# A change to a kernel

A Trainium2 kernel in Tile. Each change is traced through the code before it is run; then its result is given, and at the end why.

## The inputs

From the reference program:

~~~python
D_MODEL = 1024
BATCH = 1
SEQ = 1024
DEPTH = 1
PLE_DIM = 256
HEAD_DIM = 64
RWKV_HEADS = 8
RWKV_DIM = RWKV_HEADS * HEAD_DIM
DECAY_LORA = 64
ICLR_LORA = 64
GATE_LORA = 128
GN_EPS = 64e-5
ATTN_GROUPS = ((128, 1), (512, 4), (2048, 16))
HEADS_PER_GROUP = 4
ATTN_HEADS = HEADS_PER_GROUP * len(ATTN_GROUPS)
ATTN_DIM = ATTN_HEADS * HEAD_DIM
ATTN_OUT_DIM = HEADS_PER_GROUP * HEAD_DIM
BAND_BLOCK = 128
ROPE_THETA = 10000.0
NEG_INF = -1e30
D_FF = 2816
RMS_EPS = 1e-6
N_BRANCHES = 2
RWKV_COLS = 3 * RWKV_DIM + DECAY_LORA + ICLR_LORA + GATE_LORA
ATTN_COLS = 3 * ATTN_DIM
GATE_COLS = N_BRANCHES * D_MODEL
IN_COLS = RWKV_COLS + ATTN_COLS + GATE_COLS
kernel_name = 'hybrid_rwkv7_dilated_attn_macaron_block'
_first_inputs = setup_inputs
_narrow_inputs = setup_inputs
~~~

The reference program's inputs, by name, type and shape:

~~~text
x: float32 [1, 1024, 1024]
p: float32 [1, 1, 1024, 256]
positions: int32 [1, 1024]
ffn1_norm: float32 [1, 1024]
ffn1_w_gate: float32 [1, 1024, 2816]
ffn1_w_up: float32 [1, 1024, 2816]
ffn1_w_down: float32 [1, 2816, 1024]
mix_norm: float32 [1, 1024]
w_in: float32 [1, 1024, 6144]
rwkv_mu: float32 [1, 1792]
rwkv_w0: float32 [1, 512]
rwkv_w2: float32 [1, 64, 512]
rwkv_a0: float32 [1, 512]
rwkv_a2: float32 [1, 64, 512]
rwkv_g2: float32 [1, 128, 512]
rwkv_k_k: float32 [1, 512]
rwkv_k_a: float32 [1, 512]
rwkv_r_k: float32 [1, 8, 64]
rwkv_gn_w: float32 [1, 512]
rwkv_gn_b: float32 [1, 512]
q_norm: float32 [1, 64]
k_norm: float32 [1, 64]
w_br_rwkv: float32 [1, 512, 1024]
w_br_attn: float32 [1, 256, 1024]
w_out: float32 [1, 1024, 1024]
ffn2_norm: float32 [1, 1024]
ffn2_w_gate: float32 [1, 1024, 2816]
ffn2_w_up: float32 [1, 1024, 2816]
ffn2_w_down: float32 [1, 2816, 1024]
ple_norm: float32 [1, 1024]
ple_w_gate: float32 [1, 1024, 1024]
ple_w_proj: float32 [1, 256, 1024]
~~~

## The kernel

This version passes the check below. Parts that the changes do not touch are left out, as marked.

~~~python
from contextlib import ExitStack
import numpy as np
import concourse.bass as bass
import concourse.tile as tile
from concourse import mybir
from concourse._compat import with_exitstack
F32 = mybir.dt.float32
F32R = mybir.dt.float32r
I32 = mybir.dt.int32
AF = mybir.ActivationFunctionType
ALU = mybir.AluOpType
AX = mybir.AxisListType
PSUM = bass.MemoryType.PSUM
DRAM = bass.MemoryType.DRAM
P = 128
# ... lines 16 to 18 left out
KB = 8
FF = 2816
NFB = FF // P
HALF = 512
# ... lines 23 to 84 left out
def weave(streams, until, burst=0.9):
# ... lines 86 to 92 left out
    while streams and not until():
# ... lines 94 to 97 left out
        dense = [e for e in ok if e[0] == "F"]
        small_ok = [e for e in ok if e[0] != "F"]
# ... lines 100 to 121 left out
        if r[0]:
            hist.append((now, now + r[0], 1.0 if pick[0] == "F" else r[3] if len(r) > 3 else 0.3))
# ... lines 124 to 126 left out
        if pick[0] == "F":
# ... lines 128 to 131 left out
class K:
    def __init__(self, ctx, tc, a):
# ... lines 134 to 136 left out
        self.wp = ctx.enter_context(self.pool("wp"))
        self.dp = ctx.enter_context(tc.tile_pool(name="dp", bufs=1, space=DRAM))
# ... lines 139 to 146 left out
    def t(self, pool, shape, tag, dt=F32, bufs=None):
        kw = {} if bufs is None else {"bufs": bufs}
        return pool.tile(shape, dt, tag=tag, name=self.nm(tag), **kw)
# ... lines 150 to 184 left out
    def split(self, dst, src, lo_eng=None, hi_scale=None):
        nc = self.nc
        nc.scalar.activation(dst[:, 0], src, AF.Copy)
        (lo_eng or nc.vector).tensor_tensor(out=dst[:, 1], in0=src, in1=dst[:, 0].bitcast(F32), op=ALU.subtract)
    def wchunk(self, src, kdim, pool=None, tag="wsp", bufs=3):
# ... lines 190 to 193 left out
        sp = self.t(pool or self.wp, [P, 2, 1024], tag, dt=F32R, bufs=bufs)
        self.split(sp[:, :, :n], st[:, :n], lo_eng=nc.gpsimd)
# ... lines 196 to 201 left out
    def norm_sq(self, x, i, sp, junk=None):
# ... lines 203 to 218 left out
    def form(self, F, n, q):
        if n in F:
            return F[n][q]
        hp, fb = F["pools"]
        pool, tag = {1: (fb, "f1%d"), 2: (hp, "h%d0"), 3: (hp, "h%d1"), 4: (hp, "h%d0"), 5: (hp, "h%d1"), 6: (fb, "f6%d"),
                     7: (fb, "f7%d")}[n]
        F[n] = [self.t(pool, [P, 2, HALF], tag % (b + (4 if n in (4, 5) else 0)), dt=F32R) for b in range(4)]
        return F[n][q]
    def f32_slot(self, F, tag, shape):
        return self.t(F["pools"][1], shape, tag)
    def xnorm(self, x, hf, ss, sp, out):
# ... lines 230 to 233 left out
        for i in range(4):
# ... lines 235 to 239 left out
            xn.append(xt)
# ... lines 241 to 247 left out
    def forms_0(self, F, xn, gcol, nq, pp):
        V, A = self.nc.vector, self.nc.scalar
        F["B21"] = [self.f32_slot(F, f"f6{2 + q2}", [P, 2, HALF]) for q2 in range(2)]
        for q in range(4):
# ... lines 252 to 254 left out
            f = self.form(F, 2, q)
# ... lines 256 to 258 left out
            b21 = F["B21"][q // 2][:, q % 2]
# ... lines 260 to 263 left out
            self.split(self.form(F, 4, q), t)
            yield
    def forms_1(self, F, xn, gcol, fw, sp, pp):
        V, A, G = self.nc.vector, self.nc.scalar, self.nc.gpsimd
        b12, b11, b22, b21 = [], [], [], F["B21"]
        for q2 in range(2):
            b11.append(self.t(sp, [P, 2, HALF], "act", bufs=3))
            for q in range(2):
                f = F[2][2 * q2 + q]
                G.tensor_tensor(out=b11[q2][:, q], in0=f[:, 0].bitcast(F32), in1=f[:, 1].bitcast(F32), op=ALU.add)
        for q in range(4):
            g1, g2 = self.col(gcol, q), self.col(gcol, 4 + q)
            if q % 2 == 0:
                b12.append(self.t(self.wp, [P, 1024], "wst", bufs=2).rearrange("p (q f) -> p q f", q=2))
                b22.append(self.f32_slot(F, f"f6{q // 2}", [P, 2, HALF]))
# ... lines 279 to 284 left out
        def put(n, op, l, r):
            nonlocal flip
            for q2 in range(2):
# ... lines 288 to 292 left out
                for q in range(2):
                    flip = not flip
                    self.split(self.form(F, n, 2 * q2 + q), t[:, q], lo_eng=V if flip else G)
# ... lines 296 to 305 left out
    def st_raw(self, w, p, wr):
        R = self.t(wr, [P, 4, HALF], "wr", bufs=2)
# ... lines 308 to 331 left out
    def st_pre_ops(self, Rs, nq):
        G = self.nc.gpsimd
        out = []
        for R, tag in zip(Rs, ("nta", "ntb")):
# ... lines 336 to 338 left out
            self.split(X[:, :, 0], R[:, 3], lo_eng=G)
            self.split(X[:, :, 1], t, lo_eng=G)
            out.append({4: (X, 0), 2: (X, 1)})
        return out
    def ffn_up(self, wg, wu, F, R0, ops0, wr, nq, fw, sp, pp, actD, wd, forms):
        nc = self.nc
        V, A, G = nc.vector, nc.scalar, nc.gpsimd
# ... lines 346 to 348 left out
        def state(w, acts):
            s = S()
            s.gate, s.act, s.done, s.first = w == 0, acts, {}, acts is None
            return s
        def use(s, f, ts, v, eng):
            a = s.act[f][:, ts]
            if s.gate:
# ... lines 356 to 362 left out
        def mul(s, n, op):
# ... lines 364 to 366 left out
            self.st_mm(ps, op[n], F[n], True, True)
            return ps
        def mul_new(n2):
            items = []
            for s, n, op in n2:
                s.done[n] = self.gbank() if n == 2 else bank(n)
                items.append((s.done[n], op[n], F[n]))
            self.st_mm_new(items)
        def temp(s, tag):
            if not s.gate:
# ... lines 377 to 386 left out
        def M1(s, op):
# ... lines 388 to 390 left out
            E = V if s.first else G
# ... lines 392 to 429 left out
        def both(n):
            X = self.st_slot()
            if n == 3:
                for c in range(2):
                    self.split(X[:, :, c], R0[c][:, 0], lo_eng=G)
            else:
# ... lines 436 to 438 left out
                self.split(X, t, lo_eng=G)
# ... lines 440 to 458 left out
        def raw(i):
            if i < len(ms):
                p, w = ms[i]
                R[2 * p + w] = self.st_raw((wg, wu)[w], p, wr)
        def x3(r):
            X = self.st_slot()
            self.split(X, r[:, 0:4:3], lo_eng=G)
            return {3: (X, 0), 4: (X, 1)}
        def x4(r):
# ... lines 468 to 470 left out
            self.split(X[:, :, 0], t, lo_eng=G)
            return {1: (X, 0)}
        def x1(r):
# ... lines 474 to 476 left out
            self.split(X, t, lo_eng=G)
            return {5: (X, 0), 2: (X, 1)}
        def x2(r):
# ... lines 480 to 482 left out
            self.split(X, t, lo_eng=G)
# ... lines 484 to 492 left out
        for i, (p, w) in enumerate(ms):
            nop = {}
            nr = R.get(2 * p + w + 1)
            def nxt(f):
                if nr is not None:
                    nop.update(f(nr))
                elif f in (x3, x1):
                    step = 0 if f is x3 else 1
                    last[2][step] = self.down_forms0(last, step, F["pools"][0], nq)
# ... lines 502 to 517 left out
            if i == len(ms) - 2:
                last = self.down_first(actD, wd, wr)
# ... lines 520 to 523 left out
    def down_first(self, actD, wd, wr):
        b, a = (self.t(wr, [P, 4, HALF], "wr", bufs=2) for _ in range(2))
# ... lines 526 to 528 left out
    def down_aform(self, hp, n=None):
        self.nform = self.nform + 1 if n is None else n
        return self.t(hp, [P, 2, HALF], f"h{self.nform % 8}0", dt=F32R)
    def down_forms_53(self, hp, s, a, b, fives):
        V = self.nc.vector
        W = self.st_slot()
        V.tensor_tensor(out=s, in0=a[0], in1=a[1], op=ALU.add)
        X5, X3 = self.down_aform(hp, fives), self.down_aform(hp)
        self.split(X5, s)
        self.split(X3, a[0])
        V.tensor_tensor(out=b[0], in0=b[0], in1=b[1], op=ALU.subtract)
        self.split(W, b[2], lo_eng=self.nc.gpsimd)
        return {5: (X5, W[:, :, 1]), 3: (X3, W[:, :, 0])}
    def down_forms0(self, first, p, hp, nq):
        b, a, _ = first
        return self.down_forms_53(hp, self.t(nq, [P, HALF], ("nta", "ntb")[p]), (a[:, 2 * p], a[:, 2 * p + 1]),
                                  (b[:, 2 * p], b[:, 2 * p + 1], b[:, 2 * p:2 * p + 2]), 4 if p == 0 else None)
    def ffn_down(self, x, load_x, actD, wd, wr, hp, sp, pp, gcol, first, hT, hook, preload):
        nc = self.nc
        V, A, G = nc.vector, nc.scalar, nc.gpsimd
# ... lines 549 to 553 left out
        def load_a(th, par, t):
            m = 2 if (th, par) == (1, 1) else 4
            n = min(m, NP - m * t)
            if m == 2:
                d = self.t(hp, [P, 2, HALF], f"h{t}1")
            else:
                d = self.t(sp, [P, 4, HALF], "a2" if th != par else "a1", bufs=3)
            o = 2 * m * t + par
            nc.sync.dma_start(d[:, :n], actD[o:o + 2 * n - 1:2, :, th * HALF:(th + 1) * HALF].rearrange("c p f -> p c f"))
            for q in range(n):
                aa[th, par, m * t + q] = d[:, q]
        def load_b(g, b):
            p0 = per[g] * b
            n = min(per[g], NP - p0)
            R = self.t(wr, [P, 4, HALF], "wr", bufs=2)
# ... lines 569 to 577 left out
            if g == 1:
                W = self.t(self.wp, [P, 1024], "wst", bufs=2).rearrange("p (q n) -> p q n", q=2)
# ... lines 580 to 599 left out
        def add(eng, out, l, r, op=ALU.add):
            eng.tensor_tensor(out=out, in0=l, in1=r, op=op)
        def forms(g, p):
            a11, a12, a21, a22 = (aa.get((th, par, p)) for th in range(2) for par in range(2))
            b = bb[p]
            ws = lambda: self.t(sp, [P, HALF], "ws", bufs=2)
            if g == 0:
                return self.down_forms_53(hp, ws(), (a11, a12), b, None)
            W = self.st_slot()
            if g == 1:
                s = ws()
                add(V, s, a11, a22)
                X1, X4 = self.down_aform(hp), self.down_aform(hp)
                self.split(X1, s)
                self.split(X4, a22)
                add(V, b[0], b[0], b[3], ALU.subtract)
                add(V, b[1], b[1], b[3])
                self.split(W, b[2], lo_eng=G)
# ... lines 618 to 629 left out
            self.split(W[:, :, 0], s)
            self.split(W[:, :, 1], t, lo_eng=G)
# ... lines 632 to 634 left out
        def drain(n, i, ps):
            for th, c, sg in dest[n]:
                xs = x[4 * th + i][:, c * HALF:(c + 1) * HALF]
# ... lines 638 to 656 left out
        for s, (g, p) in enumerate(steps):
# ... lines 658 to 673 left out
            if g == 3:
                if p == 0:
                    xt = [self.t(hp, [P, D], f"h{6 + q}1") for q in range(2)] + [self.t(sp, [P, D], f"x{q}n") for q in "ab"]
                    xn = self.xnorm(x, 0, self.ss, sp, lambda i: xt[i])
                elif 2 <= p < 10:
                    hT[p - 2][0] = self.half(hp, p - 2, 0)
# ... lines 680 to 684 left out
    def rwkv(self, hT, sp, pp, filler):
# ... lines 686 to 709 left out
        def zblock(blk, W, hf, dst):
            ps = self.gbank()
            for kb in range(KB):
                self.mm3(ps, (W[:, 0, kb], W[:, 1, kb]), self.hs(hT, kb, hf * HALF, HALF), kb == 0, kb == KB - 1)
                if kb < KB - 1:
# ... lines 715 to 729 left out
        def zw(blk):
            return self.wchunk(w_in[:, blk * P:(blk + 1) * P].rearrange("(k p) n -> p k n", p=P), KB)
# ... lines 732 to 737 left out
        for hf in range(2):
# ... lines 739 to 753 left out
        def zstage(u):
# ... lines 755 to 761 left out
            for x in (1, 0, 2):
                W = zw(4 * x + hb)
# ... lines 764 to 790 left out
        weave([["B", sb()], ["C", sc()], ["A", sa()], ["F", sz()]] + filler, lambda: ("c", len(units) - 1) in done, BURST)
        return yT
    def wkv_a(self, env, hb, hf, u):
        nc = self.nc
        V, A, G, PE = nc.vector, nc.scalar, nc.gpsimd, nc.tensor
        ident = self.ident
        sp, pp, c = env["sp"], env["pp"], env["c"]
        lora, wl, hw0, ka2, rki, smask = (env[n] for n in ("lora", "wl", "hw0", "ka2", "rki", "smask"))
        fs = slice(hb * P, (hb + 1) * P)
        hsl = slice(hf * HALF, (hf + 1) * HALF)
# ... lines 801 to 804 left out
        PE.matmul(ps, lhsT=wl[0:64, fs], rhs=lora[0:64, hsl], start=True, stop=True)
        PE.matmul(ps2, lhsT=wl[64:128, fs], rhs=lora[64:128, hsl], start=True, stop=True)
        sg = self.t(sp, [P, 8, 65], "sg")
        G.memset(sg[:, :, 0:1], 0.0)
# ... lines 809 to 831 left out
        G.tensor_tensor(out=k, in0=k, in1=f, op=ALU.mult)
# ... lines 833 to 846 left out
        G.tensor_tensor(out=QR[:, :, 2:4], in0=p2(r), in1=Pe2[:, :, :, 1:65], op=ALU.mult)
# ... lines 848 to 882 left out
        at = self.t(sp, [64, 16, 16], "at")
# ... lines 884 to 889 left out
        G.memset(XT, 0.0)
        G.memset(XT.rearrange("p a b -> p (a b)")[:, 0:256:17], 1.0)
# ... lines 892 to 911 left out
        G.tensor_tensor(out=rk, in0=r, in1=k, op=ALU.mult)
# ... lines 913 to 938 left out
        G.memset(TT, 0.0)
# ... lines 940 to 945 left out
    def wkv_b(self, env, hb, hf, u):
        nc = self.nc
        V, A, G, PE = nc.vector, nc.scalar, nc.gpsimd, nc.tensor
        ident = self.ident
        sp, pp = env["sp"], env["pp"]
# ... lines 951 to 954 left out
        hsl = slice(hf * HALF, (hf + 1) * HALF)
# ... lines 956 to 1020 left out
        G.memset(N1[:, :, 16:32], 0.0)
# ... lines 1022 to 1041 left out
        if hf == 0:
            G.memset(S[:, 0], 0.0)
# ... lines 1044 to 1076 left out
    def wkv_c(self, env, hb, hf, u):
        nc = self.nc
        V, A, G, PE = nc.vector, nc.scalar, nc.gpsimd, nc.tensor
        ident = self.ident
        sp, pp = env["sp"], env["pp"]
# ... lines 1082 to 1085 left out
        hsl = slice(hf * HALF, (hf + 1) * HALF)
        vr = (slice(0, 64), slice(64, 128))
        gs = self.t(sp, [P, HALF], "gsl", bufs=1)
        nc.sync.dma_start(gs.rearrange("p (i f) -> p i f", i=4), gD[hsl, fs].rearrange("(i p) f -> p i f", p=P))
# ... lines 1090 to 1112 left out
        G.tensor_tensor(out=i4(yc), in0=i4(yc), in1=gn[:, 0:1].to_broadcast([P, 4, P]), op=ALU.mult)
        G.tensor_tensor(out=i4(yc), in0=i4(yc), in1=gn[:, 1:2].to_broadcast([P, 4, P]), op=ALU.add)
        for e in range(2):
            G.tensor_tensor(out=hs_(sq)[vr[e]], in0=UV[vr[e], :, e].rearrange("p i (h s) -> p i h s", h=2),
                            in1=bc(bon)[vr[e]], op=ALU.mult)
        G.tensor_tensor(out=yc, in0=yc, in1=sq, op=ALU.add)
# ... lines 1119 to 1125 left out
        nc.sync.dma_start(yT[hb, :, hsl], yo)
        yield 0.43, 0
    def gate_w(self, b, *to):
        c0 = GATE0 + b * P
        return self.wchunk(self.a["w_in"][:, c0:c0 + P].rearrange("(k p) n -> p k n", p=P), KB, *to)
    def gate(self, hT, W, b, hf, gD, st, more):
        ps = self.gbank()
        for kb in range(KB):
            self.mm3(ps, (W[:, 0, kb], W[:, 1, kb]), self.hs(hT, kb, hf * HALF, HALF), kb == 0, kb == KB - 1)
            if kb < KB - 1:
# ... lines 1136 to 1139 left out
    def gates(self, hT, sp, gD, blocks):
        for b in blocks:
            W = self.gate_w(b)
            for hf in range(2):
                st = self.t(sp, [P, HALF], "gst2", bufs=2)
                yield from self.gate(hT, W, b, hf, gD, st, hf == 0)
    def rope(self, sp, ta, tb):
        nc, a = self.nc, self.a
        V, A = nc.vector, nc.scalar
# ... lines 1149 to 1199 left out
    def qkv_tile(self, hT, W, tok, dst, more):
        ps = self.gbank(256)
        for kb in range(KB):
# ... lines 1203 to 1205 left out
            self.mm3(ps, (t[:, 0, tk], t[:, 1, tk]), (w[:, 0, kb % 4], w[:, 1, kb % 4]), kb == 0, kb == KB - 1)
            if kb % 2 and kb < KB - 1:
# ... lines 1208 to 1210 left out
    def qkv_first(self, hT, sp, rawD):
        for x in range(3):
            W = self.qkv_weights(0, x)
# ... lines 1214 to 1218 left out
    def qkv_gemm(self, hT, sp, sp1, env, vD):
        done = env["done"]
        for g in range(1, NG):
            for x in range(2):
                yield lambda: g == 1 and x == 0 or ("post", g - 1 + x, 1 - x, 1) in done
                W = self.qkv_weights(g, x)
# ... lines 1225 to 1231 left out
            W = self.qkv_weights(g, 2)
            if g == 1:
                vt = env["v"][g] = self.t(sp1, [P, NT, 256], "vt", bufs=2)
# ... lines 1235 to 1243 left out
            if g == 2:
                yield lambda: ("core", 0) in done
                vt = env["v"][g] = self.t(sp1, [P, NT, 256], "vt", bufs=2)
# ... lines 1247 to 1250 left out
    def qk_post(self, sp, sp1, pp, rawD, env):
        nc = self.nc
        V, A, G, PE = nc.vector, nc.scalar, nc.gpsimd, nc.tensor
        done = env["done"]
        for g in range(NG):
            yield lambda: g < 2 or ("core", g - 2) in done
            tr = [self.t(sp, [P, 2, T], f"qkT{qk}", bufs=2) for qk in range(2)]
            for n in range(4):
                qk, hf = (n % 2, n // 2) if g == 0 else (n // 2, n % 2)
                Ct, St = self.rt[qk]
                if g == 0:
                    raw = self.t(sp1, [P, T], f"ot{n % 2}").rearrange("p (i h d) -> p i h d", i=4, h=4)
# ... lines 1263 to 1273 left out
                G.tensor_tensor(out=t1, in0=raw, in1=bc(Ct, 0, 64), op=ALU.mult)
# ... lines 1275 to 1304 left out
    def unperm(self, dst, src, g, b):
        A = self.nc.scalar
# ... lines 1307 to 1316 left out
    def attn_core(self, sp, sp1, pp, cm, oD, stD, env):
        nc = self.nc
        V, A, G, PE = nc.vector, nc.scalar, nc.gpsimd, nc.tensor
        done = env["done"]
        for g in range(NG):
# ... lines 1322 to 1352 left out
            for j in range(NT):
# ... lines 1354 to 1363 left out
                yield 0.86 * nk, 0
                if j + 1 < NT:
                    if j == 3:
                        yield lambda: have(1)
                    scores(j + 1)
                    yield 0.43 * nks[j + 1], 0.3
                yield lambda: g == 0 or ("v", g, j) in done
                vt = env["v"][g]
                if j % 4 == 0:
                    po = [self.t(pp, [P, 4, P], "po", bufs=2) for _ in range(2)]
                for pr in range(2):
                    for h in range(2):
                        for kt in range(nk):
                            PE.matmul(po[pr][64 * h:64 * h + 64, j % 4],
                                      lhsT=vt[:, k0 // P + kt, (2 * pr + h) * 64:(2 * pr + h) * 64 + 64],
                                      rhs=PT[:, kt, 2 * pr + h], start=(kt == 0), stop=(kt == nk - 1))
                if j == 3:
                    ot = [self.t(sp1, [P, T], f"ot{pr}") for pr in range(2)]
                if j % 4 == 3:
                    for pr in range(2):
                        self.unperm(ot[pr], po[pr].rearrange("p j f -> p (j f)"), g, j // 4)
                yield 0.43 * nk, 1.0
            for pr in range(2):
                nc.sync.dma_start(oD[g, pr], ot[pr])
            for w in range(2):
                row = self.t(sp, [P, 4, 2 * P], "S", bufs=2)[0:4].rearrange("p h f -> p (h f)")
                for b in range(2):
                    pt = self.t(pp, [P, 4, P], "pt", bufs=2)
                    for q in range(4):
                        PE.transpose(pt[0:4, q], st[:, w, 4 * b + q], self.ident)
                    self.unperm(row, pt[0:4].rearrange("p j f -> p (j f)"), g, b)
                nc.sync.dma_start(stD[2 * g + w], row)
                yield 1.7, 0
            done.add(("core", g))
    def attn_combine(self, sp, oD, stD, fD, dst, out):
        nc = self.nc
        V, A, G = nc.vector, nc.scalar, nc.gpsimd
        ml = self.t(sp, [32, 6, P], "ml")
        nc.sync.dma_start(ml, stD.rearrange("w h (j f) -> (h j) w f", f=P))
        os_ = {}
        def load_o(hf, pr):
            o = os_[hf, pr] = self.t(sp, [P, 3, HALF], "ob", bufs=2)
            nc.sync.dma_start(o, oD[:, pr, :, hf * HALF:(hf + 1) * HALF].rearrange("g p f -> p g f"))
        load_o(0, 0)
        load_o(0, 1)
        m = [ml[:, 2 * g] for g in range(3)]
        l = [ml[:, 2 * g + 1] for g in range(3)]
        M = self.t(sp, [32, P], "cM")
        V.tensor_tensor(out=M, in0=m[0], in1=m[1], op=ALU.max)
        V.tensor_tensor(out=M, in0=M, in1=m[2], op=ALU.max)
        e = self.t(sp, [32, 3, P], "ce")
        for g in range(3):
            V.tensor_tensor(out=e[:, g], in0=m[g], in1=M, op=ALU.subtract)
        A.activation(e, e, AF.Exp)
        den = self.t(sp, [32, 3, P], "cden")
        for g in range(3):
            V.tensor_tensor(out=den[:, g], in0=e[:, g], in1=l[g], op=ALU.mult)
        V.tensor_tensor(out=M, in0=den[:, 0], in1=den[:, 1], op=ALU.add)
        V.tensor_tensor(out=M, in0=M, in1=den[:, 2], op=ALU.add)
        V.reciprocal(M, M)
        V.tensor_tensor(out=e, in0=e, in1=M[:, None].to_broadcast([32, 3, P]), op=ALU.mult)
        nc.sync.dma_start(fD.rearrange("g h (j f) -> (h j) g f", f=P), e)
        yield 0, 10
        for hf in range(2):
            hsl = slice(hf * HALF, (hf + 1) * HALF)
            for pr in range(2):
                if hf:
                    load_o(hf, pr)
                fb = self.t(sp, [P, 3, HALF], "fb", bufs=2)
                for h in range(2):
                    nc.sync.dma_start(fb[64 * h:64 * h + 64], fD[:, 2 * pr + h, hsl].partition_broadcast(64))
                o = os_[hf, pr]
                V.tensor_tensor(out=o[:, 0:2], in0=o[:, 0:2], in1=fb[:, 0:2], op=ALU.mult)
                G.tensor_tensor(out=o[:, 2], in0=o[:, 2], in1=fb[:, 2], op=ALU.mult)
                V.tensor_tensor(out=o[:, 0], in0=o[:, 0], in1=o[:, 1], op=ALU.add)
                V.tensor_tensor(out=o[:, 0], in0=o[:, 0], in1=o[:, 2], op=ALU.add)
                self.split(dst[pr][:, :, hsl], o[:, 0])
                yield 0, 4
            out["ya", hf] = True
    def branch_r(self, h2, yT, gateD, mx, out, ready):
# ... lines 1444 to 1450 stand in the diff
            nc.sync.dma_start(st, yT[hb])
            yr.append([self.half(h2, hb, hf) for hf in range(2)])
            for hf in range(2):
# ... lines 1454 to 1461 stand in the diff
                nc.sync.dma_start(th, gateD[b, :, hf * HALF:(hf + 1) * HALF])
                ps = self.gbank()
                for kb in range(4):
                    self.mm3(ps, (w[:, 0, kb], w[:, 1, kb]), self.hs(yr, kb, hf * HALF, HALF), kb == 0, kb == 3)
                    if kb < 3:
                        yield 0.65, 0, True
                nc.vector.scalar_tensor_tensor(out=rp[b // 2][hf][:, b % 2], in0=th, scalar=1.0, in1=ps, op0=ALU.add,
# ... lines 1469 to 1475 stand in the diff
        mT = out["mT"] = [[None, None] for _ in range(KB)]
        wa = [self.wchunk(a["w_br_attn"][:, q * 512:(q + 1) * 512].rearrange("(k p) n -> p k n", p=P), 2)
              for q in range(2)]
        for hf in range(2):
# ... lines 1480 to 1495 stand in the diff
        out["merged"] = True
    def half(self, h2, b, hf):
        return self.t(h2, [P, 2, HALF], f"h{b}{hf}", dt=F32R)
    def wcol(self, w, n, q, *to):
        return self.wchunk(w[q * 256:(q + 1) * 256, n * HALF:(n + 1) * HALF].rearrange("(k p) n -> p k n", p=P), 2, *to)
    def out_proj(self, mT, x, W, sp, pp, ready):
        nc = self.nc
        w_out = self.a["w_out"]
        W = [W, []]
        for n in range(2):
            ns = slice(n * HALF, (n + 1) * HALF)
            for i in range(NT):
                ps = self.t(pp, [P, HALF], "dn", bufs=3)
                for kb in range(KB):
                    w = W[n][kb // 2][:, :, kb % 2]
                    self.mm3(ps, self.hs(mT, kb, i * P, P), (w[:, 0], w[:, 1]), kb == 0, kb == KB - 1)
                nc.vector.scalar_tensor_tensor(out=x[i][:, ns], in0=ps, scalar=0.5, in1=x[i][:, ns], op0=ALU.mult,
                                               op1=ALU.add)
                if n == 0 and 1 <= i < 4:
                    W[1].append(self.wcol(w_out, 1, i - 1))
                elif n == 0 and i == NT - 1:
                    W[1].append(self.wcol(w_out, 1, 3, sp, "wo", 4))
                if n == 1:
                    ready(i)
    def ple_proj(self, sp, pp):
        nc, a = self.nc, self.a
        ppD = self.t(self.dp, [T, D], "ppD")
        pn = []
        for hf in range(2):
            t = self.t(sp, [P, 4, 256], "pn", bufs=2)
            nc.sync.dma_start(t, a["p"][hf * HALF:(hf + 1) * HALF].rearrange("(i p) f -> p i f", p=P))
            pn.append(t)
        Wp = [self.wchunk(a["ple_w_proj"][:, n * HALF:(n + 1) * HALF].rearrange("(k p) n -> p k n", p=P), 2)
              for n in range(2)]
        pT = self.t(sp, [P, 2, 2, T], "pT", dt=F32R)
        for hf in range(2):
            for kb in range(2):
                ps = self.t(pp, [P, HALF], "tr", bufs=3)
                for i in range(4):
                    nc.tensor.transpose(ps[:, i * P:(i + 1) * P], pn[hf][:, i, kb * P:(kb + 1) * P], self.ident)
                self.split(pT[:, kb, :, hf * HALF:(hf + 1) * HALF], ps)
        yield ppD
        for i in range(NT):
            ts_ = slice(i * P, (i + 1) * P)
            st = self.t(sp, [P, D], "pst", bufs=2)
            for n in range(2):
                ps = self.t(pp, [P, HALF], "dn", bufs=3)
                for kb in range(2):
                    self.mm3(ps, (pT[:, kb, 0, ts_], pT[:, kb, 1, ts_]), (Wp[n][:, 0, kb], Wp[n][:, 1, kb]), kb == 0, kb == 1)
                if n:
                    nc.vector.tensor_copy(st[:, n * HALF:(n + 1) * HALF], ps)
                else:
                    nc.scalar.activation(st[:, n * HALF:(n + 1) * HALF], ps, AF.Copy)
            nc.scalar.dma_start(ppD[ts_], st)
            if i >= 3:
                yield
    def ple(self, hT, x, ppD, out, W, xn, hp, wr, sp, pp):
        nc = self.nc
        V, A = nc.vector, nc.scalar
        W = {0: W}
        for n in range(2):
            ns = slice(n * HALF, (n + 1) * HALF)
            for i in range(NT):
                ts_ = slice(i * P, (i + 1) * P)
                pw = self.t(sp, [P, HALF], "x%sn" % "ab"[i % 2])
                nc.scalar.dma_start(pw, ppD[ts_, ns])
                ps = self.t(pp, [P, HALF], "dn", bufs=6)
                for kb in range(KB):
                    if n == 0 and i == 3:
                        hT[kb][1] = self.half(hp, kb, 1)
                        self.norm_kb(xn, kb, PC_NP, hT[kb][1], self.gbank())
                    w = W[n][kb // 2][:, :, kb % 2]
                    self.mm3(ps, self.hs(hT, kb, i * P, P), (w[:, 0], w[:, 1]), kb == 0, kb == KB - 1)
                sg = self.t(sp, [P, HALF], "ws", bufs=2)
                A.activation(sg, ps, AF.Sigmoid)
                V.tensor_tensor(out=sg, in0=sg, in1=pw, op=ALU.mult)
                V.tensor_tensor(out=sg, in0=sg, in1=x[i][:, ns], op=ALU.add)
                nc.sync.dma_start(out[ts_, ns], sg)
                if n == 0 and i == 2:
                    W[1] = [self.wcol(self.a["ple_w_gate"], 1, q, *((wr, "wr", 2) if q == 3 else ())) for q in range(4)]
    def mixer(self, hT, D_, gates0, hp, mx):
        nc = self.nc
        done = set()
        gates = self.gates(hT, mx, D_["gate"], range(gates0, 16))
        def fill():
            yield from take(gates, max(NFIRST - gates0, 0) * 16)
            yield from self.qkv_first(hT, mx, D_["raw"])
            done.add("raw0")
            yield from gates
            done.add("gates")
        filler = [["F", fill()]]
        with self.pool("rsp") as sp, self.pool("rpp", space=PSUM) as pp:
            D_["y"] = self.rwkv(hT, sp, pp, filler)
        with self.pool("as1") as sp1, self.pool("as2", side="right") as sp, self.pool("app", space=PSUM) as pp:
            cm = self.consts(sp, "cst_a")
            self.rt = []
            for qk in range(2):
                tt = [self.t(sp, [P, NT, 64], f"rope{qk}{w}") for w in range(2)]
                for w in range(2):
                    nc.scalar.dma_start(tt[w], self.ropeD[qk, w])
                self.rt.append(tt)
            env = dict(done=done, raw={}, qk={}, v={}, mx=mx)
            weave(filler, lambda: "raw0" in done)
            vt = self.t(sp1, [P, NT, 256], "vt", bufs=2)
            nc.scalar.dma_start(vt, D_["raw"][2])
            env["v"][0] = vt
            out = {}
            br = ["F", self.branch_r(hp, D_["y"], D_["gate"], mx, out, lambda: "gemm" in done and "gates" in done)]
            weave([["B", self.attn_core(sp, sp1, pp, cm, D_["o"], D_["st"], env)],
                   ["C", self.qk_post(sp, sp1, pp, D_["raw"], env)],
# ... lines 1606 to 1616 stand in the diff
    nc = tc.nc
    k = K(ctx, tc, a)
    k.setup()
    xD = [k.t(k.dp, [T, D], f"xD{q}") for q in range(2)]
    actD = [k.t(k.dp, [NFB, P, T], f"actD{q}") for q in range(2)]
    def x_slots(fb):
        return [k.t(fb, [P, D], f"f7{i}") for i in range(4)] + [k.t(fb, [P, D], f"f1{i}") for i in range(4)]
    def rows(i):
        return slice(i * P, (i + 1) * P)
    wrs, nqs, ops = ExitStack(), ExitStack(), ExitStack()
    wr = wrs.enter_context(k.pool("wr"))
    hps = ExitStack()
    hp = hps.enter_context(k.pool("hp", side="right"))
    with k.pool("fb", side="right") as fb, k.pool("f1p", space=PSUM) as pp, k.pool("nq") as nq:
        F = {"pools": (hp, fb)}
        x = x_slots(fb)
        wg, wu = a["ffn1_w_gate"], a["ffn1_w_up"]
        with k.pool("p0") as sp:
            pg = k.ple_proj(sp, pp)
            ppD = next(pg)
            for i in range(NT):
                nc.sync.dma_start(x[i], a["x"][rows(i)])
            k.setup_params(sp, pp)
            for i in range(4):
                k.norm_sq(x, i, nq)
            s0 = k.ss
            next(pg, None)
            R0 = [k.st_raw(w, 0, wr) for w in (wg, wu)]
            xn = k.xnorm(x, 0, s0, nq, lambda i: x[i])
            for i in range(4, NT):
                k.norm_sq(x, i, nq)
            xn1 = k.xnorm(x, 1, k.ss, nq, lambda i: x[4 + i])
            for _ in k.forms_0(F, xn, PC_N1, nq, pp):
                next(pg, None)
            ops0 = k.st_pre_ops(R0, nq)
            run_all(pg)
        with k.pool("fw") as fw, k.pool("fu") as sp:
            raws = k.ffn_up(wg, wu, F, R0, ops0, wr, nq, fw, sp, pp, actD[0], a["ffn1_w_down"], k.forms_1(F, xn1, PC_N1, fw, sp, pp))
    D_ = {n: k.t(k.dp, s, n) for n, s in (
        ("gate", [16, P, T]), ("raw", [3, P, NT, 256]), ("o", [NG, 2, P, T]), ("st", [2 * NG, 4, T]), ("f", [NG, 4, T]), ("v", [T, 256]))}
    hT = [[None, None] for _ in range(KB)]
    with k.pool("fd") as sp, k.pool("f1q", space=PSUM) as pp:
        x = [k.t(sp, [P, D], f"x{i}") for i in range(NT)]
        W = []
        def load_x(r):
            for i in r:
                nc.sync.dma_start(x[i], a["x"][rows(i)])
        rope = k.rope(sp, k.t(sp, [P, D], "xan"), k.t(sp, [P, D], "xbn"))
        def hook(g, p):
            if g < 2:
                run_all(take(rope, 1))
        def preload(p):
            if p in (5, 6, 9):
                W.append(k.gate_w(len(W), sp, "a2" if p == 6 else "a1", 3))
        xn = k.ffn_down(x, load_x, actD[0], a["ffn1_w_down"], wr, hp, sp, pp, PC_NM, raws, hT, hook, preload)
        gate = lambda b, hf: k.gate(hT, W[b], b, hf, D_["gate"], k.t(sp, [P, HALF], "ws", bufs=2), False)
        run_all(gate(0, 0))
        run_all(gate(1, 0))
        last = gate(2, 0)
        for kb in range(KB):
            hT[kb][1] = k.half(hp, kb, 1)
            k.norm_kb(xn, kb, PC_NM, hT[kb][1], k.t(pp, [P, HALF], "dn", bufs=6))
            next(last)
        run_all(last)
        for b in range(3):
            run_all(gate(b, 1))
        for i in range(NT):
            nc.sync.dma_start(xD[0][rows(i)], x[i])
    wrs.close()
    with k.pool("mx", side="right") as mx:
        out_, br = k.mixer(hT, D_, 3, hp, mx)
# ... lines 1688 to 1694 stand in the diff
        pp = up.enter_context(k.pool("f2p", space=PSUM))
        F = {"pools": (hp, fb)}
        x = x_slots(fb)
        for i in range(NT):
            nc.sync.dma_start(x[i], xD[0][rows(i)])
        st = {}
        def ready(i):
            k.norm_sq(x, i, nq)
            st[i // 4] = k.ss
            nc.scalar.dma_start(xD[1][rows(i)], x[i])
            if i == 3:
                st["R"] = [k.st_raw(w, 0, wr) for w in (wg, wu)]
            if i == 3:
                def slot(i):
                    if i < 2:
                        return k.t(fb, [P, D], f"f6{i}")
                    return k.t(k.wp, [P, D], "wst", bufs=2)
                xn = k.xnorm(x, 0, st[0], nq, slot)
                st["f"] = k.forms_0(F, xn, PC_N2, nq, pp)
            if 5 <= i < 7:
                next(st["f"])
            if i == 7:
                st["xn"] = k.xnorm(x, 1, st[1], nq, lambda i: k.t(fb, [P, D], f"f7{i}"))
                run_all(st["f"])
                st["ops"] = k.st_pre_ops(st["R"], nq)
        k.out_proj(mT, x, out_["W"], op, pp, ready)
        ops.close()
        with k.pool("fw2") as fw, k.pool("fu2") as sp:
            raws = k.ffn_up(wg, wu, F, st["R"], st["ops"], wr, nq, fw, sp, pp, actD[1], a["ffn2_w_down"], k.forms_1(F, st["xn"], PC_N2, fw, sp, pp))
    nqs.close()
    with k.pool("fd2") as sp, k.pool("f2q", space=PSUM) as pp:
        x = [k.t(sp, [P, D], f"x{i}") for i in range(NT)]
        hT = [[None, None] for _ in range(KB)]
        W = []
        def load_x(r):
            for i in r:
                nc.sync.dma_start(x[i], xD[1][rows(i)])
        def preload(p):
            if p in (5, 6, 9, 10):
                W.append(k.wcol(a["ple_w_gate"], 0, len(W), sp, "a1" if p % 4 == 1 else "a2", 3))
        xn = k.ffn_down(x, load_x, actD[1], a["ffn2_w_down"], wr, hp, sp, pp, PC_NP, raws, hT, lambda g, p: None, preload)
        k.ple(hT, x, ppD, out, W, xn, hp, wr, sp, pp)
    wrs.close()
    hps.close()
_SHAPES = {
    "x": (T, D), "p": (T, 256), "positions": (T,),
    "ffn1_norm": (D,), "ffn1_w_gate": (D, FF), "ffn1_w_up": (D, FF), "ffn1_w_down": (FF, D),
    "mix_norm": (D,), "w_in": (D, 6144),
    "rwkv_mu": (RWKV_COLS,), "rwkv_w0": (RW,), "rwkv_w2": (64, RW), "rwkv_a0": (RW,), "rwkv_a2": (64, RW),
    "rwkv_g2": (128, RW), "rwkv_k_k": (RW,), "rwkv_k_a": (RW,), "rwkv_r_k": (RW,), "rwkv_gn_w": (RW,),
    "rwkv_gn_b": (RW,), "q_norm": (64,), "k_norm": (64,),
    "w_br_rwkv": (RW, D), "w_br_attn": (256, D), "w_out": (D, D),
    "ffn2_norm": (D,), "ffn2_w_gate": (D, FF), "ffn2_w_up": (D, FF), "ffn2_w_down": (FF, D),
    "ple_norm": (D,), "ple_w_gate": (D, D), "ple_w_proj": (256, D),
}
def kernel(**inputs):
    import concourse.bacc as bacc
    from concourse.bass_utils import run_bass_kernel_spmd
    nc = bacc.Bacc("TRN2", target_bir_lowering=False, num_devices=1)
    arrays, a = {}, {}
    for name, shape in _SHAPES.items():
        arrays[name] = np.ascontiguousarray(np.asarray(inputs[name]).reshape(shape))
    arrays.update(CONST)
    for name, v in arrays.items():
        a[name] = nc.dram_tensor(name, v.shape, mybir.dt.from_np(v.dtype), kind="ExternalInput").ap()
    out = nc.dram_tensor("out", (T, D), F32, kind="ExternalOutput").ap()
    with tile.TileContext(nc) as tc:
        kernel_body(tc, a, out)
    r = run_bass_kernel_spmd(nc, [arrays], core_ids=[0])
    return np.asarray(r.results[0]["out"]).reshape(1, T, D)
~~~

## The check

Each version is built for the chip and then run in the instruction-level simulator with its race detector on. The run must end, and the outputs must be finite and agree with the reference within bounds. A version can fail by a data race, a semaphore race, a deadlock, NaN or inf, wrong values, a read of memory that it has not written, or a refusal by the build. The simulator fills memory that was never written with NaN and refuses most reads of bytes that still belong to an earlier tile. Tile gives a tile its slot at its first write; tiles of one tag take their slots in the order in which the code first writes them, while other ready work may be reordered; a deadlock over slots is found when the kernel is built.

## Change 1, to the kernel above

~~~diff
--- before.py
+++ after.py
@@ -1444,7 +1444,7 @@
         nc, a = self.nc, self.a
         yield ready
         wc = lambda q: self.wchunk(a["w_br_rwkv"][:, q * 256:(q + 1) * 256].rearrange("(k p) n -> p k n", p=P), 4)
-        W = [wc(0)]
+        W = [wc(q) for q in range(3)]
         yr = []
         for hb in range(4):
             st = self.t(self.wp, [P, T], "wst", bufs=2)
@@ -1454,8 +1454,8 @@
                 self.split(yr[hb][hf], st[:, hf * HALF:(hf + 1) * HALF])
         rp = out["rp"] = [[self.t(h2, [P, 2, HALF], f"h{4 + q}{hf}") for hf in range(2)] for q in range(4)]
         for b in range(KB):
-            if b % 2 == 0 and b < 6:
-                W.append(wc(b // 2 + 1))
+            if b == 2:
+                W.append(wc(3))
             w = W[b // 2][:, :, :, (b % 2) * P:(b % 2) * P + P]
             for hf in range(2):
                 th = self.t(mx, [P, HALF], "gst2", bufs=2)
@@ -1469,7 +1469,7 @@
                                                op1=ALU.mult)
                 yield 0.65, 0
         out["br"] = True
-    def merge_a(self, ya, h2, gateD, sp, out, op):
+    def merge_a(self, ya, h2, gateD, wr, out, op):
         nc, a = self.nc, self.a
         V, G = nc.vector, nc.gpsimd
         out["W"] = []
@@ -1480,16 +1480,20 @@
             hsl = slice(hf * HALF, (hf + 1) * HALF)
             yield lambda: ("ya", hf) in out and "br" in out
             for b in range(KB):
-                th = self.t(sp, [P, HALF], "tha", bufs=2)
-                nc.sync.dma_start(th, gateD[8 + b, :, hsl])
+                if b % 4 == 0:
+                    ths = self.t(wr, [P, 4, HALF], "wr", bufs=2)
+                    nc.sync.dma_start(ths, gateD[8 + b:12 + b, :, hsl].rearrange("c p f -> p c f"))
+                th = ths[:, b % 4]
                 pa = self.gbank()
                 for kb in range(2):
                     w = wa[b // 4][:, :, kb, (b % 4) * P:(b % 4) * P + P]
                     self.mm3(pa, (w[:, 0], w[:, 1]), (ya[kb][:, 0, hsl], ya[kb][:, 1, hsl]), kb == 0, kb == 1)
                 V.scalar_tensor_tensor(out=th, in0=th, scalar=1.0, in1=pa, op0=ALU.add, op1=ALU.mult)
-                G.tensor_tensor(out=th, in0=th, in1=out["rp"][b // 2][hf][:, b % 2], op=ALU.add)
+                rp = out["rp"][b // 2][hf][:, b % 2]
+                s = th if b == KB - 1 else rp
+                G.tensor_tensor(out=s, in0=th, in1=rp, op=ALU.add)
                 mT[b][hf] = self.half(h2, b, hf)
-                self.split(mT[b][hf], th)
+                self.split(mT[b][hf], s)
                 if hf and b % 2:
                     out["W"].append(self.wcol(a["w_out"], 0, b // 2, op, "wo", 4))
                 yield 1.3, 2.6
@@ -1606,11 +1610,11 @@
                    ["F", self.qkv_gemm(hT, sp, sp1, env, D_["v"])]] + filler + [br],
                   lambda: ("core", NG - 1) in done and "gates" in done)
         return out, br
-    def merged(self, h2, D_, out, br, op):
+    def merged(self, h2, D_, out, br, wr, op):
         with self.pool("mg", side="right") as sp1, self.pool("cb") as sp:
             ya = [self.t(sp1, [P, 2, T], f"ya{pr}", dt=F32R) for pr in range(2)]
             weave([["C", self.attn_combine(sp, D_["o"], D_["st"], D_["f"], ya, out)],
-                   ["F", self.merge_a(ya, h2, D_["gate"], sp1, out, op)], br], lambda: "merged" in out)
+                   ["F", self.merge_a(ya, h2, D_["gate"], wr, out, op)], br], lambda: "merged" in out)
         return out["mT"]
 @with_exitstack
 def kernel_body(ctx, tc, a, out):
@@ -1688,7 +1692,7 @@
         wr = wrs.enter_context(k.pool("wr2"))
         nq = nqs.enter_context(k.pool("nq2"))
         op = ops.enter_context(k.pool("op"))
-        mT = k.merged(hp, D_, out_, br, op)
+        mT = k.merged(hp, D_, out_, br, wr, op)
     wg, wu = a["ffn2_w_gate"], a["ffn2_w_up"]
     with ExitStack() as up:
         fb = up.enter_context(k.pool("fb2", side="right"))
~~~

### Trace

1. Hunks in order.
 - `branch_r` top: `wc(0)` becomes `wc(0..2)`, made before `yr`. Tags touched: `wsp` (bufs 3) and its staging tag `wst` (bufs 2).
 - Loop: chunk 3 is made at `b == 2`. The old code made chunks 1, 2 and 3 at b = 0, 2 and 4.
 - `merge_a` signature: `sp` becomes `wr`.
 - `merge_a` body: the `tha` tile (bufs 2, 2 KiB) becomes `ths` `[P, 4, HALF]`, tag `wr`, bufs 2, one DMA per four blocks. The sum goes to `rp`, except at b = 7, and the split reads `s`.
 - `merged` and its caller pass `wr`.

2. Names. `wr = wrs.enter_context(k.pool("wr2"))` stands before `mT = k.merged(hp, D_, out_, br, wr, op)`. `merged` hands it to `merge_a` in the slot its signature expects. `ths` is set at b = 0, because 0 % 4 == 0, so `th` has an owner on every trip. No remaining printed line of `merge_a` uses `sp`.

3. The DMA for `ths`. `gateD` is `[16, P, T]`. At b = 0 the slice is 8:12 and at b = 4 it is 12:16, the last legal block. The rearrange gives `[P, 4, 512]`, equal to the tile, and the SBUF side steps partitions only in dim 0. Block b is at index b % 4: b = 5 reads row 12 + 1 = 13 = 8 + 5. Writers of `gateD` are traced before `"gates"` is in `done`, and the DRAM tile is tracked.

4. Slots of tag `wr`. Four `ths` tiles are made: (hf0,b0), (hf0,b4), (hf1,b0), (hf1,b4). The third waits for the last reader of the first, which is the add or split of hf0, b = 3. That work does not depend on the third tile. Later `st_raw` makes two more `wr` tiles of the same shape, after every `ths` reader has been traced. This rotation contains no cycle.

5. Does the in-place add destroy data still wanted? `rp[b // 2][hf][:, b % 2]` is read once in the merge, by its own b. `G.tensor_tensor(out=s, in0=th, in1=rp, ...)` has output and input on identical elements, all in SBUF, so GpSimd may execute it and no shifted overlap exists. `rp` is F32, as `th` was, so the arithmetic and split operands are unchanged.

6. Can `mT` overwrite an `rp` that is still needed? `rp[q][hf]` has tag `h{4+q}{hf}`, and `mT[b][hf]` has tag `h{b}{hf}`.
 - b = 0..3 reuse the `yr` slots. The merge waits for `"br" in out`, so all `yr` readers are traced.
 - b = 4 takes `rp[0]`, last read by the split of b = 1. Its own `s` is in `rp[2]`.
 - b = 5 takes `rp[1]`, last read at b = 3.
 - b = 6 takes `rp[2]`, last read at b = 5. Its own `s` is in `rp[3]`.
 - b = 7 takes `rp[3]`, which is its own source.
 With `s = rp`, the first write of `mT[7]` would wait for a release that follows its own read. The line `s = th if b == KB - 1 else rp` sends the sum to `th`, so the last reader of `rp[3]` is the add, which precedes the split.

7. The vector operation `V.scalar_tensor_tensor(out=th, in0=th, scalar=1.0, in1=pa, ...)` has one PSUM input and an SBUF output, which satisfies the one-PSUM-input rule of the Trainium skill's page "PSUM — Partial Sum Buffer". No PSUM allocation changes.

8. Weight slots in `branch_r` alone. W0, W1 and W2 fill the three `wsp` slots. At b = 2, W3 takes W0's slot, whose readers are b = 0 and 1, already traced. W3 is indexed at b = 6 and 7 as `W[3]`; indices 0..2 exist from the start. Staging passes W0, W1, W2 and then four `yr` tiles through two `wst` slots. Each staging tile is freed once its split has run, and all three splits have slots.

9. Interaction with `merge_a`, which makes two `wsp` tiles, `wa`, before its first yield. Suppose `branch_r` has started. From `yield ready` through the first matmul no yield is printed, so W0..W2 and all of `yr` are traced together. If `merge_a` then enters at b = 0, tag order is W0 W1 W2 wa0 wa1 W3. wa0 waits for b = 1's matmuls, wa1 for b = 3's, W3 for b = 5's. Those matmuls, and the operations that free their banks, need only W0, W1, W2, `yr`, `gst2` and `rp` tiles and PSUM. They are ready work, and the staging slots held by wa0 and wa1 block only W3, not needed until b = 6. No cycle.

10. Suppose `branch_r` has not started when `merged` opens and `merge_a` is picked first. Tag order is wa0 wa1 W0 W1 W2. wa0 and wa1 stay live until the merge, which needs all of `br`. W1's split then waits for W0's release, after b = 1's matmuls. W1 and W2 staging hold both `wst` slots, and `yr`'s `st` tiles come after them in that tag. The b = 0 matmuls need `yr`, so this order would be a cycle. The old code, with only W0 ahead of `yr`, escaped it.

11. Is the order of step 10 reached? The mixer's weave ends at `("core", NG - 1) in done and "gates" in done`, and `br` is ready at `"gemm"` and `"gates"`. The last core needs every `("v", 2, j)` from the gemm, and afterwards still has yields: pair stores, transposes and two `yield 1.7, 0`. `br` is a dense stream in that same weave, so a start before the end is likely if gates end earlier. The pick rule of `weave` is left out, as is the gemm's tail, so this is not proved by printed lines.

12. Space. During `merged`, the `ths` tiles now use 2 × 8 = 16 KiB of `wr` and `mg` loses 4 KiB, a net +12 in bytes used. Visible: hp 64, wsp 24, wst 8, wr 16, wo 32, ya 16, gst2 4, and cb 3 + 12 + 0.5 + 1.5 + 1.5 + 12 = 30.5, together 194.5 KiB of about 208. The following phase in passing code shows hp 64, fb 48, wp 32, wr 16, wo 32 and nta/ntb 4, together 196 KiB, on the same constants. The merge phase is lower by 1.5 KiB unless `mx` holds other tags, which are left out. No overflow is shown.

13. Forecast. The riskiest new access is the split from `rp` into `mT` slots of the same tags, closed by `s = th if b == KB - 1 else rp`. The remaining exposure is the unproved start order of `br` (a slot deadlock at build), then the unseen `mx` tags. The printed lines favour `br` starting in the attention tail, so a pass is the likelier result.

Verdict before the run: it passes the check (chance of passing: 76 in 100).

### Result

The version passed the check.

## Why change 1 passed

A near version deadlocked:

~~~text
DeadlockException: Deadlock detected!
Tile h70_2330_15174 (needed by I-15175, InstActivation from kernel.py::187) is waiting for a slot of tag 'h70' of pool 'hp' (bufs=1); all of that tag's slots are held by h70_2211_14504.
Tile h71_2354_15289 (needed by I-15290, InstActivation from kernel.py::187) is waiting for a slot of tag 'h71' of pool 'hp' (bufs=1); all of that tag's slots are held by h71_2212_14505.
Tile dn_2372_15410 (needed by I-15411, InstMatmult from kernel.py::199) is waiting for a slot of tag 'dn' of pool 'f2p' (bufs=3); all of that tag's slots are held by dn_2365_15322, dn_2366_15348, dn_2369_15379.
[cut]
~~~

From that version to this one:

~~~diff
--- before.py
+++ after.py
@@ -1491,7 +1491,8 @@
                 V.scalar_tensor_tensor(out=th, in0=th, scalar=1.0, in1=pa, op0=ALU.add, op1=ALU.mult)
                 rp = out["rp"][b // 2][hf][:, b % 2]
-                G.tensor_tensor(out=rp, in0=th, in1=rp, op=ALU.add)
+                s = th if b == KB - 1 else rp
+                G.tensor_tensor(out=s, in0=th, in1=rp, op=ALU.add)
                 mT[b][hf] = self.half(h2, b, hf)
-                self.split(mT[b][hf], rp)
+                self.split(mT[b][hf], s)
                 if hf and b % 2:
                     out["W"].append(self.wcol(a["w_out"], 0, b // 2, op, "wo", 4))
~~~

The riskiest place is b = 7 of the merge. `rp[3][hf]` has tag `h7{hf}`, and so does `mT[7][hf]`, made by `self.half(h2, b, hf)`. The message gives that tag one slot (`bufs=1`). A tile keeps its slot until its last accessor is done, and a new tile takes one at its first write, which for `mT[7]` is the ScalarE copy in `split`.

In the near version the sum stays in `rp` and `self.split(mT[b][hf], rp)` reads it. The copy must then write `mT[7]` before `rp[3]` is released, yet it is itself a reader of `rp[3]`. The message fits for both halves: h70_2330_15174 and h71_2354_15289, each needed by an `InstActivation` from `kernel.py::187`, wait for slots held by h70_2211_14504 and h71_2212_14505. The blocked `dn` tile in `f2p` is likely the output projection, waiting downstream for `mT[7]`.

`s = th if b == KB - 1 else rp` puts the last sum in the `ths` tile, so the add is the last accessor of `rp[3]` and precedes the copy. For b = 4, 5 and 6 the destination covers `rp[0]`, `rp[1]` and `rp[2]`, last used at b = 1, 3 and 5, while the source lies in `rp[2]`, `rp[2]` and `rp[3]`. The rule comes from Tile's slot accounting and the message.

On a chip. No chip run of this version is shown, and a pass in the simulator leaves that open.

The trace in hindsight. Step 6 decided it: it predicted the near version's self-wait and named the line that removes it. Step 4's "add or split" is the add alone, since the b = 3 split reads `rp`.

Step 12's "net +12" is not growth in reserved space: `wr2`, with the `wr` slots that `st_raw` uses later, is opened before `k.merged` with or without the change. Its 194.5 KiB also omits `nq2`, open at the same time, while the 196 KiB comparison counts 4 KiB for it. The build's success settles the space.

Steps 10 and 11 rest on the left-out picks of `weave`. The pass shows that the cycle of step 10 was not met in this build; that starting order itself was not run.

To carry over. When a sum is redirected into a buffer whose tag a later destination shares with one slot, run each trip and check that the copy filling the new tile does not read the tile holding that slot; the last trip may be the one where they meet.
